# A change to a kernel

A Trainium2 kernel in Tile. Each change is traced through the code before it is run; then its result is given, and at the end why.

## The inputs

From the reference program:

~~~python
D_MODEL = 1024
BATCH = 1
SEQ = 512
DEPTH = 2
HEAD_DIM = 64
A_WIDTH = D_MODEL // 2
A_HEADS = A_WIDTH // HEAD_DIM
CHUNK = 128
B_WIDTH = D_MODEL // 2
CONV_WIDTH = 31
IN_WIDTH = 2 * A_WIDTH + 2 * B_WIDTH
ATTN_HEADS = D_MODEL // HEAD_DIM
DILATED_PATTERNS = ((128, 1), (512, 4), (2048, 16))
BLOCK = 128
ROPE_THETA = 10000.0
D_FF = 2816
FFN_CONV_WIDTH = 3
EPS = 1e-6
NEG = -1e30
NSA_Q_HEADS = 6
NSA_KV_HEADS = 2
NSA_HPG = NSA_Q_HEADS // NSA_KV_HEADS
NSA_WIDTH = NSA_Q_HEADS * HEAD_DIM
N_BRANCH = 3
NSA_KV_COLS = N_BRANCH * 2 * NSA_KV_HEADS * HEAD_DIM
CMP_BLOCK = 32
CMP_STRIDE = 16
CMP_HIDDEN = 64
SEL_BLOCK = 64
SEL_TOP_N = 16
WINDOW = 512
FORCE_SCORE = 1.0e4
GLA_HEADS = 6
GLA_DK = 32
GLA_DV = 64
GLA_WIDTH = GLA_HEADS * GLA_DV
GLA_GATE_RANK = 16
GLA_GATE_NORM = 16.0
GLA_CHUNK = 64
POOL_WINDOWS = (2, 4, 8, 16)
POOL_GROUPS = 4
POOL_GROUP = 64
POOL_WIDTH = POOL_GROUPS * POOL_GROUP
MIX_WIDTH = NSA_WIDTH + GLA_WIDTH + POOL_WIDTH
D_FF_2 = 4 * D_MODEL
def setup_inputs(seed=0):
    out = dict(first_inputs(seed))
    for name, value in second_inputs(seed + 1).items():
        if name != "x":
            out[name + "_2"] = value
    return out
def setup_inputs(seed=0):
    import zlib
    import numpy as np
    out = dict(_drawn_inputs(seed))
    spreads = {}
    factors = {'even_norm_g': 2.928,
     'even_b_in': 2.966,
     'even_v_ln_g': 8.0,
     'even_v_ln_b': 8.0,
     'even_b_s': 5.792,
     'even_conv_ln_g': 4.707,
     'even_conv_ln_b': 5.315,
     'odd_norm_g': 8.0,
     'ffn_norm_g': 2.909,
     'ffn_conv_b': 2.888,
     'cmp_pos_2': 22.687,
     'gla_b_gate_2': 8.0,
     'gla_norm_g_2': 23.32,
     'pool_scale_2': 22.406,
     'cmp_w1_2': 2.687}
    for name, (base, spread) in spreads.items():
        noise = np.random.default_rng([zlib.crc32(name.encode()), seed]).standard_normal(out[name].shape)
        drawn = base * np.exp(spread * noise) if base else spread * noise
        out[name] = jnp.asarray(drawn.astype(out[name].dtype))
    for name, factor in factors.items():
        out[name] = (out[name] * factor).astype(out[name].dtype)
    return out
~~~

## The kernel

This version passes the check below. Parts that the changes do not touch are left out, as marked.

~~~python
from collections import deque
from contextlib import ExitStack
import numpy as np
import concourse.bass as bass
import concourse.tile as tile
from concourse import mybir
from concourse._compat import with_exitstack
F32 = mybir.dt.float32
F32R = mybir.dt.float32r
AF = mybir.ActivationFunctionType
OP = mybir.AluOpType
S = 512
D = 1024
NT = 4
FF = 2816
FG1 = [(0, 11), (11, 22)]
FG2 = [(0, 11), (11, 22), (22, 32)]
ALPHA = 4.0 ** 0.25
BIG = 1.0e30
DUMP = None
def _seq_down(n):
    s = [(m, k) for m in (0, 1) for k in range(n - 1)]
    s += [(0, n - 1), (1, n - 1)]
    return s + [(m, k) for m in range(2, 8) for k in range(n)]
def _seq_out(early, late):
    s = [(m, k) for m in range(4) for k in early]
    s += [(m, k) for m in range(4) for k in late]
    return s + [(m, k) for m in range(4, 8) for k in early + late]
SEQ_EOUT = _seq_out([0, 1, 2, 3], [4, 5, 6, 7])
SEQ_WO = _seq_out([0, 1, 2, 3, 4, 5], [6, 7])
SEQ_OUT2 = _seq_out([0, 1, 6, 7], [3, 4, 5, 2])
_NQ, _NKV, _GATE, _GQ, _GK, _GV, _GLR, _GOG, _PU = 0, 384, 1152, 1170, 1362, 1554, 1938, 1954, 2338
def _r(a, n):
    return list(range(a, a + n))
# ... lines 35 to 41 left out
T_CMPK, T_CMPV, T_SLCK, T_WINK, T_Q, T_GQA, T_GKA, T_GB, T_PU, T_OG = 0, 1, 2, 3, 4, 7, 8, 9, 10, 12
def _rope_order(base):
    o = []
    for h in range(2):
        b = base + 64 * h
        o += _r(b, 16) + _r(b + 32, 16) + _r(b + 16, 16) + _r(b + 48, 16)
    return o
def _pack(w, pieces, per):
    out = []
    for i in range(0, len(pieces), per):
        out.append(np.concatenate([w[k * 128:(k + 1) * 128][:, cols] for k, cols in pieces[i:i + per]], axis=1))
    width = max(b.shape[1] for b in out)
    res = np.zeros((len(out), 128, width), w.dtype)
    for i, b in enumerate(out):
        res[i, :, :b.shape[1]] = b
    return res
def _sel(c):
    return slice(c[0], c[-1] + 1) if c == list(range(c[0], c[-1] + 1)) else c
def _weights(inp):
    segs = []
    def add(name, w, pieces, per=8):
        pieces = [(k, _sel(c)) for k, c in pieces]
        w = np.asarray(w)
        width = w[:1][:, pieces[0][1]].shape[1]
        segs.append((name, _pack(w, pieces, per), width, per, len(pieces)))
    def cols(m):
        return _r(m * 128, 128)
# ... lines 69 to 74 left out
    def ffn(l):
        up, dn = inp["ffn_w_up"][l], inp["ffn_w_down"][l]
        for g, (a, b) in enumerate(FG1):
            add(f"up{l}{g}", up, [(k, _r(FF * s + 128 * j, 128)) for j in range(a, b) for s in range(2) for k in K8])
            add(f"dn{l}{g}", dn, [(a + k, cols(m)) for m, k in _seq_down(b - a)])
# ... lines 80 to 100 left out
    def add(name, a):
        nonlocal n
        a = np.ascontiguousarray(a, dtype=np.float32)
        where[name] = n
        parts.append(a)
        n += a.shape[1]
    def cm(v):
        return np.asarray(v).reshape(-1, 128).T
    def pad(a):
        z = np.zeros((128, a.shape[1]), np.float32)
        z[:a.shape[0]] = a
        return z
# ... lines 113 to 122 left out
    for l in range(2):
        add(f"fw{l}", np.asarray(inp["ffn_conv_w"][l]).T.reshape(44, 128, 3).transpose(1, 0, 2).reshape(128, 132))
        add(f"fb{l}", cm(inp["ffn_conv_b"][l]))
        bg = np.asarray(inp["gla_b_gate_2"][l])
        add(f"bgA{l}", bg[:128, None])
        add(f"bgB{l}", np.concatenate([bg[128:], bg[128:]])[:, None])
        add(f"gg{l}", cm(inp["gla_norm_g_2"][l]))
        add(f"ps{l}", cm(inp["pool_scale_2"][l]))
        for nm in ("ln1_g", "ln1_b", "ln2_g", "ln2_b"):
            add(f"{nm}{l}", cm(inp[nm + "_2"][l]))
    add("eps6", np.full((128, 1), 1e-6))
    add("eps5", np.full((128, 1), 1e-5))
    sg = np.full((128, 1), 1.0 / 16.0)
    sg[64:] = -1.0 / 16.0
    add("sgn", sg)
    iw = np.zeros((128, 2))
    iw[:64, 0], iw[64:, 0], iw[:64, 1], iw[64:, 1] = 1 / 2, 1 / 4, 1 / 8, 1 / 16
    add("iw", iw)
    t = np.arange(16)
    ic = np.zeros((128, 2, 16))
    for g, wd in enumerate((2, 4, 8, 16)):
        ic[64 * (g % 2):64 * (g % 2) + 64, g // 2] = 1.0 / np.minimum(t + 1, wd)
    add("ic", ic.reshape(128, 32))
    return np.concatenate(parts, axis=1), where
def _rope_tab(theta_inv, rows_x1, rows_x2):
    ang = (np.arange(S, dtype=np.float32)[:, None] * theta_inv[None, :]).astype(np.float32)
    cos, sin = np.cos(ang).astype(np.float32), np.sin(ang).astype(np.float32)
    c, s = np.ones((128, S), np.float32), np.zeros((128, S), np.float32)
    for h in range(2):
        for i in range(len(theta_inv)):
            a, b = 64 * h + rows_x1[i], 64 * h + rows_x2[i]
            c[a], c[b] = cos[:, i], cos[:, i]
            s[a], s[b] = sin[:, i], -sin[:, i]
    return np.stack([c, s])
def _tables():
    half = np.arange(32, dtype=np.float32)
    inv1 = np.float32(10000.0) ** (-half / np.float32(32))
    r1 = [(i if i < 16 else 16 + i) for i in range(32)]
    r2 = [r + 16 for r in r1]
    rope1 = _rope_tab(inv1.astype(np.float32), r1, r2)
    h8 = np.arange(8, dtype=np.float32)
    inv2 = np.float32(500000.0) ** (-h8 * np.float32(2.0) / np.float32(16))
    rope2 = _rope_tab(inv2.astype(np.float32), list(range(8)), list(range(8, 16)))
    i = np.arange(128)[:, None]
    j = np.arange(128)[None, :]
    def lnc(d):
        dist = d * 128 + i - j
        c = ((dist >= 0) & (dist <= 128)).astype(int) + ((dist >= 0) & (dist % 4 == 0)) + ((dist >= 0) & (dist % 16 == 0))
        return np.where(c > 0, 8.0 * np.log(np.maximum(c, 1)), -BIG)
    m1 = np.concatenate([lnc(2), lnc(2), lnc(1), lnc(0)], axis=1)
    tri = np.where(j <= i, 0.0, -BIG)
    m2 = np.concatenate([np.zeros((128, 384)), tri], axis=1)
    tok = np.arange(S).reshape(4, 128)
    n = np.arange(31)
    mc = np.where((16 * n + 31)[None, None, :] <= tok[:, :, None], 0.0, -BIG)
    mcmp = np.full((128, 4, 32), -BIG)
    mcmp[:, :, :31] = mc.transpose(1, 0, 2)
    misc = np.concatenate([
        np.eye(128), np.ones((128, 128)), np.kron(np.eye(2), np.ones((64, 64))),
        mcmp.reshape(128, 128),
        (j >= i).astype(np.float64),
        np.tile((np.arange(64)[None, :] >= np.arange(64)[:, None]).astype(np.float64), (2, 1)),
    ], axis=1)
    sc = np.ones((128, S))
    sc[:, ::64] = 0.0
    tabs = np.stack([rope1[0], rope1[1], rope2[0], rope2[1], m1, m2, sc]).astype(np.float32)
    return tabs, misc.astype(np.float32)
def pack(inp):
    inp = {k: np.asarray(v) for k, v in inp.items()}
    arrays = {}
    segs = _weights(inp)
    for name, a, *_ in segs:
        arrays["w_" + name] = a
    arrays["xT"] = np.ascontiguousarray(inp["x"][0].T.reshape(8, 128, S))
    cols, where = _columns(inp)
    arrays["cols"] = cols
    arrays["tabs"], arrays["misc"] = _tables()
    arrays["wsT"] = inp["even_w_s"][0].transpose(2, 0, 1).reshape(128, 1024)
    rows = np.stack([inp["even_b_in"][0][512:1024], inp["even_v_ln_g"][0], inp["even_v_ln_b"][0]])
    arrays["vrows"] = rows
    arrays["b_s"] = inp["even_b_s"][0]
    arrays["cw1"] = inp["cmp_w1_2"].reshape(2, 2, 16, 128, 64).transpose(0, 1, 3, 2, 4).reshape(2, 2, 128, 1024)
    arrays["cw2"] = inp["cmp_w2_2"]
    arrays["cpos"] = inp["cmp_pos_2"].reshape(2, 2, 16, 128).transpose(0, 1, 3, 2)
    g2 = inp["gla_w_gate2_2"]
    arrays["wg2"] = np.concatenate([g2, g2[:, :, 128:]], axis=2)
    arrays["pw"] = inp["pool_w_2"]
    plan = [(name, width, per, n) for name, _, width, per, n in segs]
    return {k: np.ascontiguousarray(v) for k, v in arrays.items()}, plan, where
@with_exitstack
def tile_kernel(ctx, tc, aps, out, plan, where, dump=None):
    nc = tc.nc
    V, A, G, T = nc.vector, nc.scalar, nc.gpsimd, nc.tensor
    ctx.enter_context(tc.manual_schedule())
    res = ctx.enter_context(tc.tile_pool(name="res", bufs=1))
    pp = ctx.enter_context(tc.tile_pool(name="pp", bufs=1, space=bass.MemoryType.PSUM))
    def f(ap):
        return ap.bitcast(F32)
    def page(name, n=512, dt=F32):
        return res.tile([128, n], dt, name=name)
    NSTG, NHI, LD, LS = 4, 3, 4, 1
    stg = [page(f"stg{i}", 1024) for i in range(NSTG)]
    wlo = [page(f"wlo{i}", 1024, F32R) for i in range(NHI)]
    whi = [page(f"whi{i}", 1024, F32R) for i in range(NHI)]
    X = [page(f"x{i}") for i in range(8)]
    XH, XL, MH, ML = {}, {}, {}, {}
    cst = res.tile([128, aps["cols"].shape[1]], F32, name="cst")
    misc = res.tile([128, aps["misc"].shape[1]], F32, name="misc")
    rope_c, rope_s, mask = page("rope_c"), page("rope_s"), page("mask")
    rstd, sqacc = page("rstd"), page("sqacc")
    small = page("small", 64)
    NSCR = 54
    scr = deque(range(NSCR))
    slot, names = {}, [0]
    def new_page(dt):
        i = scr.popleft()
        names[0] += 1
        p = res.tile([128, 512], dt, name=f"pg{names[0]}", tag=f"pg{i}")
        slot[id(p)] = (i, p)
        return p
    banks = deque(pp.tile([128, 512], F32, name=f"bank{i}") for i in range(8))
    ident = misc[:, 0:128]
    ones = misc[:, 128:256]
    bones = misc[:, 256:384]
    mcmp = misc[:, 384:512].rearrange("p (i n) -> p i n", i=4)
    tri_st = misc[:, 512:640]
    tri64 = misc[:, 640:704]
    def col(name, i=0):
        return cst[:, where[name] + i:where[name] + i + 1]
    done = set()
    fast, slow, wait = [], [], deque()
    MAXSLOW = [2]
    def spawn(g):
        fast.append(g)
    def queue(g):
        wait.append(g)
    def step(lst):
        for g in list(lst):
            try:
                next(g)
            except StopIteration:
                lst.remove(g)
    def pump():
        step(fast)
        while wait and len(slow) < MAXSLOW[0]:
            slow.append(wait.popleft())
        step(slow)
    def drain():
        n = 0
        while fast or slow or wait:
            pump()
            n += 1
            assert n < 100000, "stuck"
    def until(*flags):
        while not all(f in done for f in flags):
            yield
    def need(flag):
        n = 0
        while flag not in done:
            pump()
            n += 1
            assert n < 100000, f"stuck on {flag}"
    def take(n, dt=F32):
        while len(scr) < n:
            yield
        return [new_page(dt) for _ in range(n)]
    def grab(n, dt=F32):
        k = 0
        while len(scr) < n:
            pump()
            k += 1
            assert k < 100000, "no page"
        return [new_page(dt) for _ in range(n)]
    def give(*ps):
        for p in ps:
            scr.append(slot.pop(id(p))[0])
    held = {"dense": 0, "task": 0}
    owner = {}
    NDENSE, NTASK = 5, 4
    def hold(who):
        b = banks.popleft()
        held[who] += 1
        owner[id(b)] = who
        return b
    def bank_task():
        while not banks or held["task"] >= NTASK:
            yield
        return hold("task")
    def bank_now():
        k = 0
        while not banks or held["dense"] >= NDENSE:
            pump()
            k += 1
            assert k < 100000, "no bank"
        return hold("dense")
    def free_bank(b):
        held[owner[id(b)]] -= 1
        banks.append(b)
    def drop(*dicts):
        for d in dicts:
            give(*d.values())
            d.clear()
    blocks, first_piece = [], []
    pieces = []
    for name, width, per, n in plan:
        nb = -(-n // per)
        for b in range(nb):
            cnt = min(per, n - b * per)
            for i in range(cnt):
                pieces.append((len(blocks), i * width, width))
            blocks.append((name, b, cnt * width))
    wpos = {"dma": 0, "split": 0, "piece": 0, "block": -1}
    def load(i):
        nm, b, w = blocks[i]
        nc.sync.dma_start(stg[i % NSTG][:, :w], aps["w_" + nm][b][:, :w])
        wpos["dma"] = i + 1
    def w_next():
        bi, off, width = pieces[wpos["piece"]]
        wpos["piece"] += 1
        if bi != wpos["block"]:
            wpos["block"] = bi
            while wpos["split"] <= min(bi + LS, len(blocks) - 1):
                i = wpos["split"]
                if wpos["dma"] <= i:
                    load(i)
                w = blocks[i][2]
                s, h = stg[i % NSTG][:, :w], whi[i % NHI][:, :w]
                A.copy(h, s)
                V.tensor_tensor(wlo[i % NHI][:, :w], s, f(h), OP.subtract)
                wpos["split"] += 1
            while wpos["dma"] <= min(bi + LD, len(blocks) - 1):
                load(wpos["dma"])
        return whi[bi % NHI][:, off:off + width], wlo[bi % NHI][:, off:off + width]
    def mm3(o, lh, ll, rh, rl, start, stop):
        T.matmul(o, lh, rh, start=start, stop=False, skip_group_check=True)
        T.matmul(o, lh, rl, start=False, stop=False, skip_group_check=True)
        T.matmul(o, ll, rh, start=False, stop=stop, skip_group_check=True)
# ... lines 360 to 376 left out
    def dense_n(width, flag, on_done):
        bk = [bank_now() for _ in range(NT)]
        for k in range(8):
            need(flag(k))
            wh, wl = w_next()
            for t in range(NT):
                sl = slice(t * 128, (t + 1) * 128)
                mm3(bk[t][:, :width], XH[k][:, sl], XL[k][:, sl], wh, wl, k == 0, k == 7)
            pump()
        for t in range(NT):
            on_done(t, bk[t])
    def split(h, l, src):
        A.copy(h, src)
        V.tensor_tensor(l, src, f(h), OP.subtract)
    def rms_part(tag, m, g):
        XH[m], XL[m] = yield from take(2, F32R)
        A.activation(XH[m], X[m], AF.Identity, scale=g)
        dst = sqacc if m == 0 else (yield from take(1))[0]
        A.activation(dst, X[m], AF.Square)
        yield
        V.scalar_tensor_tensor(XL[m], X[m], g, f(XH[m]), OP.mult, OP.subtract)
        if m:
            G.tensor_tensor(sqacc, sqacc, dst, OP.add)
            give(dst)
        done.add((tag, m))
    def rms_rstd(tag, nat=False):
        yield from until(*[(tag, m) for m in range(8)])
        yield
        yield
# ... lines 406 to 425 left out
        def ev(m, b):
            def go():
                V.tensor_tensor(X[m], X[m], b, OP.add)
                free_bank(b)
                if last:
                    yield from rms_part(tag, m, col(gname, m))
                return
                yield
            spawn(go())
# ... lines 435 to 463 left out
    def dbg(name, tiles):
        if dump and name in dump:
            drain()
            for i, t in enumerate(tiles):
                nc.sync.dma_start(aps["dbg_" + name][i], t)
    def even():
# ... lines 470 to 473 left out
        with tc.tile_pool(name="even", bufs=1) as ep:
            ws = ep.tile([128, 1024], F32, name="ws")
            nc.gpsimd.dma_start(ws, aps["wsT"])
            vrow = ep.tile([128, 1536], F32, name="vrow")
            nc.gpsimd.dma_start(vrow, aps["vrows"].rearrange("a n -> (a n)").partition_broadcast(128))
            bs = ep.tile([128, 4, 128], F32, name="bs")
            for h in range(8):
                nc.gpsimd.dma_start(bs[64 * (h % 2):64 * (h % 2) + 64, h // 2, :], aps["b_s"][h].partition_broadcast(64))
            hp = [ep.tile([128, 544], F32, name=f"hp{j}") for j in range(4)]
# ... lines 483 to 486 left out
            C, U, VN, E = {}, {}, {}, {}
            def zb_done(m, b):
                j, s = divmod(m, 2)
                def go():
                    yield from until((tag, "rstd"))
                    p, = yield from take(1)
                    V.tensor_tensor(p, b, rstd, OP.mult)
                    free_bank(b)
                    E[m] = p
                    yield
                    if s == 1:
                        A.activation(p, p, AF.Sigmoid, bias=col("b_in", 12 + j))
                        yield
                        V.scalar_tensor_tensor(hp[j][:, 32:544], E[m - 1], col("b_in", 8 + j), p, OP.add, OP.mult)
                        give(E[m - 1], p)
                        queue(conv(j))
                spawn(go())
            def conv(j):
                c, = yield from take(1)
                C[j] = c
                w0 = where["cw"] + 31 * j
                V.tensor_scalar(c, hp[j][:, 2:514], cst[:, w0:w0 + 1], col("cb", j), OP.mult, OP.add)
                for tap in range(1, 31):
                    V.scalar_tensor_tensor(c, hp[j][:, 2 + tap:514 + tap], cst[:, w0 + tap:w0 + tap + 1], c, OP.mult, OP.add)
                    if tap % 2 == 0:
                        yield
                done.add(("conv", j))
            def conv_out():
                yield from until(*[("conv", j) for j in range(4)])
                rs, = yield from take(1)
                yield from ln_stats([C[j] for j in range(4)], 4, 512, "eps6", rs)
                for j in range(4):
                    V.tensor_tensor(C[j], C[j], rs, OP.mult)
                    A.activation(C[j], C[j], AF.Silu, scale=col("clg", j), bias=col("clb", j))
                    yield
                    MH[4 + j], ML[4 + j] = yield from take(2, F32R)
                    split(MH[4 + j], ML[4 + j], C[j])
                    give(C[j])
                    done.add(("mix", 4 + j))
                    yield
                give(rs)
            def v_done(t, b):
                def go():
                    yield from until((tag, "rstd"))
                    p, = yield from take(1)
                    VN[t] = p
                    V.scalar_tensor_tensor(p, b, small[:, 2 * t:2 * t + 1], vrow[:, 0:512], OP.mult, OP.add)
                    free_bank(b)
                    A.activation(p, p, AF.Gelu_apprx_tanh)
                    yield
                    st = small[:, 8 + 8 * t:16 + 8 * t]
                    V.bn_stats(st[:, 0:6], p)
                    V.bn_aggr(st[:, 6:8], st[:, 0:6])
                    A.activation(st[:, 0:1], st[:, 7:8], AF.Sqrt, bias=col("eps6"))
                    yield
                    V.reciprocal(st[:, 0:1], st[:, 0:1])
                    V.tensor_scalar(p, p, st[:, 6:7], st[:, 0:1], OP.subtract, OP.mult)
                    V.tensor_tensor(p, p, vrow[:, 512:1024], OP.mult)
                    V.tensor_tensor(p, p, vrow[:, 1024:1536], OP.add)
                    done.add(("v", t))
                spawn(go())
            def u_done(j, b):
                def go():
                    p, = yield from take(1)
                    V.tensor_tensor(p, b, rstd, OP.mult)
                    free_bank(b)
                    A.activation(p, p, AF.Gelu_apprx_tanh, bias=col("b_in", j))
                    yield
                    yield from until(*[("v", t) for t in range(NT)])
                    mb = yield from bank_task()
                    for c in range(NT):
                        for e in range(2):
                            h = 2 * j + e
                            T.matmul(mb[64 * e:64 * e + 64, c * 128:(c + 1) * 128], VN[c][:, h * 64:h * 64 + 64],
                                     ws[:, h * 128:(h + 1) * 128], start=True, stop=True, skip_group_check=True)
                    yield
                    q, = yield from take(1)
                    q3 = q.rearrange("p (c t) -> p c t", c=4)
                    V.tensor_tensor(q3, mb.rearrange("p (c t) -> p c t", c=4),
                                    bs[:, j, None, :].to_broadcast([128, 4, 128]), OP.add)
                    free_bank(mb)
                    V.tensor_tensor(q, q, p, OP.mult)
                    yield
                    MH[j], ML[j] = yield from take(2, F32R)
                    split(MH[j], ML[j], q)
                    give(p, q)
                    done.add(("mix", j))
                spawn(go())
            xf = lambda k: (tag, k)
            dense_t([(m, k) for m in range(8) for k in range(8)], XH, XL, xf, zb_done)
            queue(conv_out())
            dense_n(512, xf, v_done)
            dense_t([(m, k) for m in range(4) for k in range(8)], XH, XL, xf, u_done)
            drop(XH, XL)
            dense_t(SEQ_EOUT, MH, ML, lambda k: ("mix", k), residual("f0", "ffn_g0"))
            drain()
            drop(VN, MH, ML)
        for k in range(8):
            done.discard(("mix", k))
    def ffn(l, nxt, gname, nat):
        tag = f"f{l}"
        with tc.tile_pool(name=f"ffn{l}", bufs=1) as fp:
            NU = 4
            up = [fp.tile([128, 516], F32, name=f"up{i}") for i in range(NU)]
            for t in up:
                G.memset(t[:, 0:4], 0.0)
            ctr = [0]
            for gi, (a, b_) in enumerate(FG1):
                E = {}
                def up_done(m, b, a=a, E=E, gi=gi):
                    j, s = divmod(m, 2)
                    ch = (a + j) + 22 * s
                    w0 = where[f"fw{l}"] + 3 * ch
                    def go():
                        yield from until((tag, "rstd"))
                        u = up[ctr[0] % NU]
                        ctr[0] += 1
                        V.tensor_tensor(u[:, 4:516], b, rstd, OP.mult)
                        free_bank(b)
                        c, = yield from take(1)
                        A.activation(c, u[:, 4:516], AF.Identity, scale=cst[:, w0 + 2:w0 + 3], bias=col(f"fb{l}", ch))
                        yield
                        V.scalar_tensor_tensor(c, u[:, 3:515], cst[:, w0 + 1:w0 + 2], c, OP.mult, OP.add)
                        V.scalar_tensor_tensor(c, u[:, 2:514], cst[:, w0:w0 + 1], c, OP.mult, OP.add)
                        if s == 0:
                            A.activation(c, c, AF.Silu)
                            E[j] = c
                            done.add((tag, gi, "g", j))
                        else:
                            yield from until((tag, gi, "g", j))
                            V.tensor_tensor(c, c, E[j], OP.mult)
                            yield
                            MH[j], ML[j] = yield from take(2, F32R)
                            split(MH[j], ML[j], c)
                            give(c, E[j])
                            done.add((tag, gi, j))
                    spawn(go())
                n = b_ - a
                dense_t([(m, k) for m in range(2 * n) for k in range(8)], XH, XL, lambda k: (tag, k), up_done)
                if gi == len(FG1) - 1:
                    drop(XH, XL)
                dense_t(_seq_down(n), MH, ML, lambda k, gi=gi: (tag, gi, k),
                        residual(nxt, gname, gi == len(FG1) - 1, nat))
                drop(MH, ML)
            drain()
    def attention(q, k, vsel, scale, gate, O, o_ap):
        pg = (yield from take(3)) + (yield from take(6, F32R))
        P = [pg[1][:, 384:512], pg[2][:, 0:256], pg[1][:, 0:384], pg[0]]
        st = pg[2][:, 256:272]
        for i in (3, 2, 1, 0):
            w = (i + 1) * 128
            b = yield from bank_task()
            T.matmul(b[:, :w], q[:, i * 128:(i + 1) * 128], k[:, :w], start=True, stop=True)
            yield
            V.tensor_tensor_reduce(P[i], b[:, :w], mask[:, 512 - w:], 1.0, -3.0e38, OP.add, OP.max, st[:, i:i + 1])
            free_bank(b)
            V.tensor_scalar(st[:, 4 + i:5 + i], st[:, i:i + 1], -scale, None, OP.mult)
            A.activation(P[i], P[i], AF.Exp, bias=st[:, 4 + i:5 + i], scale=scale, accum_out=st[:, 8 + i:9 + i])
        yield
        V.reciprocal(st[:, 12:16], st[:, 8:12])
        if gate is not None:
            V.tensor_tensor(st[:, 12:16], st[:, 12:16], gate, OP.mult)
        for i in (3, 2, 1, 0):
            V.tensor_scalar(P[i], P[i], st[:, 12 + i:13 + i], None, OP.mult)
        yield
        PT = {}
        for gi, grp in enumerate(((0,), (1, 3), (2,))):
            b = yield from bank_task()
            c = 0
            hi, lo = pg[3 + gi], pg[6 + gi]
            for j in grp:
                PT[j] = (hi[:, c:c + 512 - 128 * j], lo[:, c:c + 512 - 128 * j])
                for i in range(j, 4):
                    T.transpose(b[:, c:c + 128], P[i][:, j * 128:(j + 1) * 128], ident)
                    c += 128
            yield
            A.copy(hi[:, :c], b[:, :c])
            V.tensor_tensor(lo[:, :c], b[:, :c], f(hi[:, :c]), OP.subtract)
            free_bank(b)
        yield
        if O["bank"] is None:
            O["bank"] = yield from bank_task()
        ob = o_ap(O["bank"])
        for j in range(4):
            vh, vl = vsel(j)
            ph, pl = PT[j]
            o = ob[:, j * 128:512]
            T.matmul(o, vh, ph, start=O["n"] == 0, stop=False, skip_group_check=True)
            T.matmul(o, vh, pl, start=False, stop=False, skip_group_check=True)
            O["n"] += 1
            T.matmul(o, vl, ph, start=False, stop=O["left"] == 1 and j == 3, skip_group_check=True)
        O["left"] -= 1
        give(*pg)
    def rope(b, cosx, sinx, shuf, dst, tmp):
        V.tensor_tensor(tmp, b, sinx, OP.mult)
        V.tensor_tensor(dst, b, cosx, OP.mult)
        V.stream_shuffle(tmp, tmp, shuf)
        V.tensor_tensor(dst, dst, tmp, OP.add)
    def odd():
        tag = "o"
        nc.gpsimd.dma_start(rope_c, aps["tabs"][0])
        nc.gpsimd.dma_start(rope_s, aps["tabs"][1])
        nc.gpsimd.dma_start(mask, aps["tabs"][4])
        shuf = _r(16, 16) + _r(0, 16)
        QK = {}
        def tabs():
            yield from until((tag, "rstd"))
            V.tensor_tensor(rope_c, rope_c, rstd, OP.mult)
            V.tensor_tensor(rope_s, rope_s, rstd, OP.mult)
            done.add((tag, "tabs"))
        spawn(tabs())
        VHd, VLd = {}, {}
        VH = lambda t, g: VHd[t, g]
        VL = lambda t, g: VLd[t, g]
        heads = [0]
        def v_done(g):
            def cb(t, b):
                def go():
                    yield from until((tag, "rstd"))
                    sc = small[:, 2 * t:2 * t + 1]
                    VHd[t, g], VLd[t, g] = yield from take(2, F32R)
                    A.activation(VH(t, g), b, AF.Copy, scale=sc)
                    yield
                    V.scalar_tensor_tensor(VL(t, g), b, sc, f(VH(t, g)), OP.mult, OP.subtract)
                    free_bank(b)
                    done.add(("vo", t, g))
                spawn(go())
            return cb
        def head(p, e, O):
# ... lines 716 to 718 left out
            rows = slice(64 * e, 64 * e + 64)
            yield from until(*[("vo", t, g) for t in range(4)])
            yield from attention(q[rows], k[rows],
                                 lambda j: (VH(j, g)[:, c * 64:c * 64 + 64], VL(j, g)[:, c * 64:c * 64 + 64]),
# ... lines 723 to 735 left out
        def qk_done(m, b):
            p, s = divmod(m, 2)
            def go():
                yield from until((tag, "tabs"))
                while heads[0] > 3:
                    yield
                d, t = yield from take(2)
                rope(b, rope_c, rope_s, shuf, d, t)
                free_bank(b)
                give(t)
                if s == 0:
                    QK[p] = [d]
                else:
                    QK[p].append(d)
                    heads[0] += 2
                    queue(head(p, 0, dict(bank=None, n=0, left=1)))
                    queue(head(p, 1, dict(bank=None, n=0, left=1)))
# ... lines 753 to 762 left out
    def layer2(l, lp):
        tag = f"h{l}"
        cw1 = lp.tile([128, 2, 1024], F32, name="cw1")
        cw2 = lp.tile([64, 128], F32, name="cw2")
        cpos = lp.tile([128, 32], F32, name="cpos")
        wg2 = lp.tile([16, 256], F32, name="wg2")
        pw = lp.tile([128, 256], F32, name="pw")
# ... lines 770 to 783 left out
        nat = lp.tile([128, 4, 48], F32, name="nat")
        kend = lp.tile([128, 4, 192], F32, name="kend")
        kct = lp.tile([128, 64], F32, name="kct")
        vcb = lp.tile([64, 128], F32, name="vcb")
        V.memset(vcb, 0.0)
        shuf = _r(8, 8) + _r(0, 8) + _r(16, 16)
        VH, VL, GV = grab(4, F32R), grab(4, F32R), grab(4)
# ... lines 791 to 795 left out
        MIXH, MIXL = MH, ML
        def na_done(t, b):
            def go():
                for br in range(2):
                    src = b[:, 128 * br:128 * br + 128].rearrange("p (g c) -> p g c", g=2)
                    dh = VH[t][:, 192 * br:192 * br + 256].rearrange("p (g c) -> p g c", g=2)[:, :, 0:64]
                    dl = VL[t][:, 192 * br:192 * br + 256].rearrange("p (g c) -> p g c", g=2)[:, :, 0:64]
                    A.copy(dh, src)
                    V.tensor_tensor(dl, src, f(dh), OP.subtract)
                A.copy(nat[:, t, 18:34], b[:, 274:290])
                A.activation(nat[:, t, 0:18], b[:, 256:274], AF.Sigmoid)
                free_bank(b)
                done.add((tag, "na", t))
                return
                yield
            spawn(go())
        def nb_done(t, b):
            def go():
                A.copy(GV[t][:, 0:384], b[:, 0:384])
                free_bank(b)
                done.add((tag, "gv", t))
                return
                yield
            spawn(go())
        GL = {}
        def gla_gates():
            yield from until(*[(tag, "na", t) for t in range(4)])
            b = yield from bank_task()
            for t in range(4):
# ... lines 825 to 857 left out
        QS = 32.0 ** -0.5
        def gla_in(m, b):
            def go():
                yield from until((tag, "gates"))
                if m == T_GQA:
                    GL["qA"], = yield from take(1)
                    V.scalar_tensor_tensor(GL["qA"], b, QS, GL["eA"], OP.mult, OP.mult)
                    free_bank(b)
                elif m == T_GKA:
                    V.tensor_tensor(GL["iA"], b, GL["iA"], OP.mult)
                    V.tensor_tensor(GL["kA"], b, GL["kA"], OP.mult)
                    free_bank(b)
                else:
                    GL["qB"], GL["iB"] = yield from take(2)
                    V.scalar_tensor_tensor(GL["qB"][0:64], b[0:64], QS, GL["eB"][0:64], OP.mult, OP.mult)
                    V.tensor_tensor(GL["iB"][0:64], b[64:128], GL["eB"][64:128], OP.mult)
                    V.tensor_tensor(GL["kB"][64:128], b[64:128], GL["kB"][64:128], OP.mult)
                    free_bank(b)
                    queue(gla_main())
                done.add((tag, "gla", m))
            spawn(go())
        def gla_main():
            yield from until(*[(tag, "gla", m) for m in (T_GQA, T_GKA, T_GB)])
            yield from until(*[(tag, "gv", t) for t in range(4)])
            for t in range(4):
                b = yield from bank_task()
                T.transpose(b[:, 0:128], GL["kA"][:, 128 * t:128 * t + 128], ident)
                T.transpose(b[:, 128:192], GL["kB"][64:128, 128 * t:128 * t + 128], ident[64:128, 64:128])
                yield
                A.copy(kend[:, t, :], b[:, 0:192])
                free_bank(b)
            give(GL["kA"], GL["kB"])
            sA, sB = yield from take(2)
            for c in range(8):
                if c < 7:
                    t, hf = divmod(c, 2)
                    rows = slice(64 * hf, 64 * hf + 64)
                    b = yield from bank_task()
                    T.matmul(b[:, 0:256], kend[rows, t, 0:128], GV[t][rows, 0:256], start=True, stop=True, skip_group_check=True)
                    T.matmul(b[0:64, 256:384], kend[rows, t, 128:192], GV[t][rows, 256:384], start=True, stop=True,
                             skip_group_check=True)
                    yield
                    for h in range(6):
                        s, e, hr = (sA, GL["eA"], slice(32 * h, 32 * h + 32)) if h < 4 else (
                            sB, GL["eB"], slice(32 * (h - 4), 32 * (h - 4) + 32))
                        dst = s[hr, 64 * (c + 1):64 * (c + 1) + 64]
                        src = b[hr, 64 * h:64 * h + 64]
                        if c == 0:
                            V.tensor_copy(dst, src)
                        else:
                            V.scalar_tensor_tensor(dst, s[hr, 64 * c:64 * c + 64], e[hr, 64 * c + 63:64 * c + 64], src,
                                                   OP.mult, OP.add)
                    free_bank(b)
                    yield
            at = yield from take(4)
            for h in range(6):
                q, kk, hr = (GL["qA"], GL["iA"], slice(32 * h, 32 * h + 32)) if h < 4 else (
                    GL["qB"], GL["iB"], slice(32 * (h - 4), 32 * (h - 4) + 32))
                b = yield from bank_task()
                for c in range(8):
                    t, hf = divmod(c, 2)
                    ck = slice(64 * c, 64 * c + 64)
                    T.matmul(b[64 * hf:64 * hf + 64, 64 * t:64 * t + 64], kk[hr, ck], q[hr, ck],
                             start=True, stop=True, skip_group_check=True, tile_position=(hr.start, 64 * hf))
                yield
                V.tensor_tensor(at[h // 2][:, 256 * (h % 2):256 * (h % 2) + 256].rearrange("p (t c) -> p t c", t=4),
                                b[:, 0:256].rearrange("p (t c) -> p t c", t=4),
                                tri64[:, None, :].to_broadcast([128, 4, 64]), OP.mult)
                free_bank(b)
            for p in range(3):
                o, sq = yield from take(2)
                for hf in range(2):
                    rows = slice(64 * hf, 64 * hf + 64)
                    ob = yield from bank_task()
                    for e in range(2):
                        h = 2 * p + e
                        q, s, hr = (GL["qA"], sA, slice(32 * h, 32 * h + 32)) if h < 4 else (
                            GL["qB"], sB, slice(32 * (h - 4), 32 * (h - 4) + 32))
                        for t in range(4):
                            c = 2 * t + hf
                            oc = ob[64 * e:64 * e + 64, 64 * t:64 * t + 64]
                            T.matmul(oc, GV[t][rows, 64 * h:64 * h + 64], at[p][rows, 256 * e + 64 * t:256 * e + 64 * t + 64],
                                     start=True, stop=c == 0, skip_group_check=True, tile_position=(64 * hf, 64 * e))
                            if c:
                                T.matmul(oc, s[hr, 64 * c:64 * c + 64], q[hr, 64 * c:64 * c + 64], start=False, stop=True,
                                         skip_group_check=True, tile_position=(hr.start, 64 * e))
                    yield
                    half = lambda x: x.rearrange("p (t hf c) -> p hf t c", t=4, hf=2)[:, hf]
                    A.activation(half(sq), ob[:, 0:256].rearrange("p (t c) -> p t c", t=4), AF.Square)
                    V.tensor_copy(half(o), ob[:, 0:256].rearrange("p (t c) -> p t c", t=4))
                    free_bank(ob)
                b = yield from bank_task()
                T.matmul(b, bones, sq, start=True, stop=True)
                yield
                A.activation(sq, b, AF.Sqrt, scale=1.0 / 64.0, bias=col("eps6"))
                free_bank(b)
                V.reciprocal(sq, sq)
                V.tensor_tensor(o, o, sq, OP.mult)
                give(sq)
                yield from until((tag, "og", p))
                V.scalar_tensor_tensor(o, o, col(f"gg{l}", p), GL["og", p], OP.mult, OP.mult)
                yield
                MIXH[3 + p], MIXL[3 + p] = yield from take(2, F32R)
                split(MIXH[3 + p], MIXL[3 + p], o)
                give(o, GL["og", p])
                done.add(mixf(3 + p))
            give(sA, sB, *at)
            give(GL["qA"], GL["qB"], GL["iA"], GL["iB"], GL["eA"], GL["eB"])
        def og_in(p, b):
            def go():
                GL["og", p], = yield from take(1)
                A.activation(GL["og", p], b, AF.Silu)
                free_bank(b)
                done.add((tag, "og", p))
                return
                yield
            spawn(go())
        def pu_in(i, b):
            def go():
                u, s, s2 = [lp.tile([128, 528], F32, name=f"pl{i}{n}", tag=f"pl{n}") for n in range(3)]
                for z in (u, s, s2):
                    G.memset(z[:, 0:16], 0.0)
                A.copy(u[:, 16:528], b)
                free_bank(b)
                yield
                hl = slice(64, 128)
                p, = yield from take(1)
                V.tensor_tensor(s[:, 16:528], u[:, 16:528], u[:, 15:527], OP.add)
                if i == 0:
                    V.tensor_tensor(s2[hl, 16:528], s[hl, 16:528], s[hl, 14:526], OP.add)
                    V.tensor_copy(s2[0:64, 16:528], s[0:64, 16:528])
                    w = s2
                else:
                    V.tensor_tensor(s2[:, 16:528], s[:, 16:528], s[:, 14:526], OP.add)
                    yield
                    V.tensor_tensor(s[:, 16:528], s2[:, 16:528], s2[:, 12:524], OP.add)
                    V.tensor_tensor(s2[hl, 16:528], s[hl, 16:528], s[hl, 8:520], OP.add)
                    V.tensor_copy(s2[0:64, 16:528], s[0:64, 16:528])
                    w = s2
                V.scalar_tensor_tensor(p, w[:, 16:528], col("iw", i), u[:, 16:528], OP.mult, OP.subtract)
                ic = cst[:, where["ic"] + 16 * i:where["ic"] + 16 * i + 16]
                V.tensor_tensor(p[:, 0:16], w[:, 16:32], ic, OP.mult)
                V.tensor_tensor(p[:, 0:16], p[:, 0:16], u[:, 16:32], OP.subtract)
                yield
                bb = yield from bank_task()
                T.matmul(bb, pw[:, 128 * i:128 * i + 128], p, start=True, stop=True)
                yield
                A.activation(p, bb, AF.Copy, scale=col(f"ps{l}", i))
                free_bank(bb)
                yield
                MIXH[6 + i], MIXL[6 + i] = yield from take(2, F32R)
                split(MIXH[6 + i], MIXL[6 + i], p)
                give(p)
                done.add(mixf(6 + i))
            spawn(go())
        NS = {}
        def compress(s, t2):
            g16 = yield from take(2)
            gt = [p.rearrange("p (r g n) -> p r g n", r=8, g=2) for p in g16]
            for g in range(2):
                for hf in range(2):
                    src = t2[g][:, 16 * hf:16 * hf + 496].rearrange("p (n r two) -> p r n two", n=31, two=2)[:, :, :, 0]
                    V.tensor_tensor(gt[hf][:, :, g, 0:31], src,
                                    cpos[:, 16 * s + 8 * hf:16 * s + 8 * hf + 8].unsqueeze(2).to_broadcast([128, 8, 31]), OP.add)
            give(*t2)
            yield
            b = yield from bank_task()
            for rr in range(16):
                T.matmul(b[0:64, 0:62].rearrange("p (g n) -> p g n", g=2), cw1[:, s, 64 * rr:64 * rr + 64],
                         gt[rr // 8][:, rr % 8, :, 0:31], start=rr == 0, stop=rr == 15)
                if rr % 4 == 3:
                    yield
            hid = g16[0]
            A.activation(hid[0:64, 0:62], b[0:64, 0:62], AF.Gelu_apprx_tanh)
            free_bank(b)
            yield
            b = yield from bank_task()
            if s == 0:
                T.matmul(b[0:64, 0:62], cw2[:, 0:64], hid[0:64, 0:62], start=True, stop=True)
                yield
                A.copy(kct[0:64, 0:31], b[0:64, 0:31])
                A.copy(kct[64:128, 0:31], b[0:64, 31:62])
            else:
                for g in range(2):
                    T.matmul(b[0:31, 64 * g:64 * g + 64], hid[0:64, 31 * g:31 * g + 31], cw2[:, 64:128], start=True, stop=True,
                             skip_group_check=True)
                yield
                for g in range(2):
                    A.copy(vcb[32 * g:32 * g + 31, 64 * g:64 * g + 64], b[0:31, 64 * g:64 * g + 64])
            free_bank(b)
            give(*g16)
            done.add((tag, "cmp", s))
        def kv_in(m, b):
            def go():
                if m == T_CMPV:
                    src = b
                else:
                    d, t = yield from take(2)
                    rope(b, rope_c, rope_s, shuf, d, t)
                    free_bank(b)
                    give(t)
                    src = d
                yield
                if m in (T_CMPK, T_CMPV):
                    t2 = yield from take(2)
                    for g in range(2):
                        A.copy(t2[g][0:64, :], src[64 * g:64 * g + 64, :])
                        A.copy(t2[g][64:128, 0:511], src[64 * g:64 * g + 64, 1:512])
                        V.memset(t2[g][64:128, 511:512], 0.0)
                    if m == T_CMPV:
                        free_bank(b)
                    else:
                        give(src)
                    queue(compress(0 if m == T_CMPK else 1, t2))
                else:
                    NS[m] = src
                    if m >= T_Q:
                        queue(nsa(m - T_Q))
            spawn(go())
        def nsa(t):
            q = NS[T_Q + t]
            O = dict(bank=None, n=0, left=5)
            gates = lambda g, br: nat[:, :, (g * 9 + t * 3 + br)]
            yield from until((tag, "cmp", 0), (tag, "cmp", 1))
            bg = [(yield from bank_task()), (yield from bank_task())]
            b4 = [b[:, 0:128].rearrange("p (i n) -> p i n", i=4) for b in bg]
            for g in range(2):
                rows = slice(64 * g, 64 * g + 64)
                for i in range(4):
                    T.matmul(b4[g][:, i, 0:31], q[rows, 128 * i:128 * i + 128], kct[rows, 0:31], start=True, stop=True,
                             skip_group_check=True)
            pc, pt = yield from take(2)
            yield
            p3 = pc[:, 0:256].rearrange("p (i g n) -> p i g n", i=4, g=2)
            for g in range(2):
                V.tensor_tensor(p3[:, :, g, 0:31], b4[g][:, :, 0:31], mcmp[:, :, 0:31], OP.add)
                free_bank(bg[g])
            V.memset(p3[:, :, :, 31:32], -BIG)
            f3 = pc[:, 0:256].rearrange("p (x n) -> p x n", x=8)
            mx, tm, sm = pc[:, 256:264], pc[:, 264:272], pc[:, 272:280]
            V.tensor_reduce(mx, f3, mybir.AxisListType.X, OP.max)
            V.tensor_scalar(tm, mx, -0.1 * BIG, None, OP.is_gt)
            V.tensor_tensor(mx, mx, tm, OP.mult)
            V.tensor_tensor(f3, f3, mx.unsqueeze(2).to_broadcast([128, 8, 32]), OP.subtract)
# ... lines 1102 to 1123 left out
            def head(g, br):
                kk = NS[(T_SLCK, T_WINK)[br]]
                rows = slice(64 * g, 64 * g + 64)
                base = 192 * br + 64 * g
                yield from until(*[(tag, "na", tt) for tt in range(4)])
                yield from attention(q[rows], kk[rows], lambda j: (VH[j][:, base:base + 128], VL[j][:, base:base + 128]),
                                     0.125, gates(g, 1 + br), O, lambda bk: bk)
# ... lines 1131 to 1143 left out
        def t_done(m, b):
            if m in (T_GQA, T_GKA, T_GB):
                gla_in(m, b)
            elif m in (T_PU, T_PU + 1):
                pu_in(m - T_PU, b)
            elif m >= T_OG:
                og_in(m - T_OG, b)
            else:
                kv_in(m, b)
# ... lines 1153 to 1158 left out
        LN = ln_block(f"m{l}", f"ln1_g{l}", f"ln1_b{l}")
# ... lines 1160 to 1178 left out
        def ev(m, b):
            def go():
                V.scalar_tensor_tensor(X[m], X[m], ALPHA, b, OP.mult, OP.add)
                free_bank(b)
                cnt[0] += 1
                if cnt[0] == 8:
                    spawn(fin())
                return
                yield
            spawn(go())
# ... lines 1189 to 1193 left out
                def go():
                    c, = yield from take(1)
                    A.activation(c, b, AF.Relu)
                    free_bank(b)
                    yield
                    V.tensor_tensor(c, c, c, OP.mult)
                    yield
                    MH[j], ML[j] = yield from take(2, F32R)
                    split(MH[j], ML[j], c)
                    give(c)
                    done.add((tag, gi, j))
                spawn(go())
            def part(m, b, first=gi == 0):
                def go():
                    if first:
                        V.scalar_tensor_tensor(X[m], X[m], ALPHA, b, OP.mult, OP.add)
                    else:
                        V.tensor_tensor(X[m], X[m], b, OP.add)
                    free_bank(b)
                    return
                    yield
                spawn(go())
            cnt = [0]
            def last(m, b, cnt=cnt):
                def go():
                    V.tensor_tensor(X[m], X[m], b, OP.add)
                    free_bank(b)
                    cnt[0] += 1
                    if cnt[0] == 8:
                        spawn(fin())
                    return
                    yield
                spawn(go())
# ... lines 1227 to 1246 left out
    def final_norm():
        for m in range(8):
            V.tensor_tensor(X[m], X[m], rstd, OP.mult)
            V.tensor_scalar(X[m], X[m], col("fin_g", m), None, OP.mult)
            XH[m], XL[m] = grab(2, F32R)
            split(XH[m], XL[m], X[m])
            done.add(("h0", m))
# ... lines 1254 to 1265 left out
    for l in range(2):
        with tc.tile_pool(name=f"l2{l}", bufs=1) as lp:
# ... lines 1268 to 1271 left out
def kernel(**inputs):
# ... lines 1273 to 1280 left out
    for name, a in packed.items():
        arrays[f"in_{name}_dram"] = a
        aps[name] = nc.dram_tensor(f"in_{name}_dram", a.shape, _mybir.dt.from_np(a.dtype), kind="ExternalInput").ap()
    out = nc.dram_tensor("out_0_dram", (8, 128, S), _mybir.dt.from_np(_np.dtype("float32")), kind="ExternalOutput").ap()
# ... lines 1285 to 1290 left out
~~~

## The check

Each version is built for the chip and then run in the instruction-level simulator with its race detector on. The run must end, and the outputs must be finite and agree with the reference within bounds. A version can fail by a data race, a semaphore race, a deadlock, NaN or inf, wrong values, a read of memory that it has not written, or a refusal by the build. The simulator fills memory that was never written with NaN and refuses most reads of bytes that still belong to an earlier tile. Tile gives a tile its slot at its first write; tiles of one tag take their slots in the order in which the code first writes them, while other ready work may be reordered; a deadlock over slots is found when the kernel is built. The race detector takes semaphore waits and drains, with what follows from them, as order. Queue order serves between TensorE's matmuls and transposes, except in the row-tile case below; on another engine it does not order a compute instruction's write after an earlier compute instruction's read, whatever the distance. It also counts as data races, when nothing orders them, two engines on one PSUM bank and 32-partition quadrant, reads included; two matmuls from different row tiles of one tiling mode into one bank and quadrant; and two Pool instructions in which different Q7 cores both read or both write the same 16 partitions, the cores being counted from each operand's start partition. A wait on an engine's compute instruction covers its earlier compute instructions. Most reads of SBUF or PSUM bytes last written under another tensor's name are refused, padding included.

## Change 1, to the kernel above

~~~diff
--- before.py
+++ after.py
@@ -220,7 +220,7 @@
         return ap.bitcast(F32)
     def page(name, n=512, dt=F32):
         return res.tile([128, n], dt, name=name)
-    NSTG, NHI, LD, LS = 4, 3, 4, 1
+    NSTG, NHI, LD, LS = 4, 4, 5, 2
     stg = [page(f"stg{i}", 1024) for i in range(NSTG)]
     wlo = [page(f"wlo{i}", 1024, F32R) for i in range(NHI)]
     whi = [page(f"whi{i}", 1024, F32R) for i in range(NHI)]
@@ -231,7 +231,7 @@
     rope_c, rope_s, mask = page("rope_c"), page("rope_s"), page("mask")
     rstd, sqacc = page("rstd"), page("sqacc")
     small = page("small", 64)
-    NSCR = 54
+    NSCR = 50
     scr = deque(range(NSCR))
     slot, names = {}, [0]
     def new_page(dt):
~~~

### Trace

1. Hunk 1 sets `NHI` 3→4, `LD` 4→5, `LS` 1→2 and keeps `NSTG` 4. It touches the lists `whi` and `wlo` (a fourth [128,1024] F32R page each) and the `i % NHI` and `i % NSTG` indices in `load` and `w_next`. Hunk 2 sets `NSCR` 54→50, so tags pg50 to pg53 vanish from `scr`. No PSUM bank, shape or explicit semaphore is altered.

2. Space. Each new page is 1024×4 = 4096 bytes per partition, two of them 8192. Four `[128, 512]` pages fewer give 4×2048 = 8192 back. The net is 0 bytes, so the res pool is as large as before and H by space closes.

3. Staging ring. Does a load overwrite a block not yet split? First trip, bi=0: `while wpos["split"] <= min(bi + LS, ...)` runs i=0,1,2, each loaded by `if wpos["dma"] <= i` and then split by `A.copy(h, s)` and `V.tensor_tensor(wlo...)`. Then dma runs 3,4,5: slots 3,0,1. Slots 0 and 1 held blocks 0 and 1, whose splits are already written in the code.
Middle, bi=10: split 12 from slot 0, then load 15 into slot 3, last block 11, split at bi=9. Unsplit blocks are 13,14,15 in slots 1,2,3. Before the change three were outstanding as well. The last trips are cut by `len(blocks) - 1`, and no index passes the end.

4. Split ring. Does split bi+2 overwrite weights still to be read? Slot (bi+2)%4 held block bi-2; with bi=10, block 12 goes to slot 0, formerly block 8. The pieces are taken in order, so block 8's last piece was handed out before block 9's first. In `dense_n`, `mm3` follows `w_next` at once. The old distance was bi+1-3 = bi-2, the same. Live are 9,10,11,12 in slots 1,2,3,0. `dense_t` is left out, so how long it keeps a returned slice is unseen, but its allowance has not shrunk. At bi=0, slots 0,1,2 are filled before the return of `whi[0]`.

5. Ordering of these accesses. The A copy and V subtract into a reused slot follow TensorE reads, and the DMA into `stg` follows the A and V reads. All are ordinary tile accesses, so Tile makes the waits; nothing is in a critical section. A `whi` page is written by A before V reads `f(h)`, and both before TensorE. That closes B and G for the fourth slots.

6. Page starvation in FFN. Can 50 pages block? XH and XL hold 16, MH and ML up to 22 for n=11, so 38. That leaves 12 for `c` and `E[j]`, two per column pair in flight. At the last group `drop(XH, XL)` comes before the down product, and `rms_part` rebuilds 16 beside 22, plus a few `dst`. It fits. A long stall at `c, = yield from take(1)` would let `up[ctr[0] % NU]` be rewritten, but 12 spare pages make that unlikely.

7. Even. XH/XL 16, VN 4, C 4, one `rs`, u's p and q 8, conv's MH/ML 8 (each then giving a C back): about 41 plus `ln_stats` pages (left out). Later MH[j] pairs are paid for by `give(p, q)`. It closes.

8. Odd. `attention` takes 3 and then 6, with two slow tasks by `MAXSLOW`. XH/XL 16, V of one g 8, QK up to 6, MH growing by 2 per pair. With four pairs done: 16+8+8+6 = 38, leaving 12: one attention of 9 fits, a second holds 3 and waits. The holder gives 9 back and the waiter is earlier in `slow` than a new head, so it gets its 6. With both g of V alive 16+16+8+6 = 46 leaves 4, which would be too few unless an attention already holds its pages. When V, QK and XH are given back lies in lines left out (`odd`, `head`), so this cannot be settled here.

9. Layer 2. VH, VL, GV 12, NS 5, GL 8 falling to 6, og 3, sA/sB/at 6, o/sq 2, pool MH 4: 38 after XH is dropped, leaving 12, enough for one attention and the two MH pages of `gla_main`. With XH still held the slow tasks queue; the og callbacks keep banks, of which five are allowed, so emission can finish and free 16. `mlp2` repeats step 6's 16 and 22 pages.

10. Weighing. The ring arithmetic holds with the old distances and the space sum is exactly neutral. The remaining danger is a stuck page wait in odd, which would be a deadlock found at build. The riskiest new access is the split into `whi[(bi+2) % 4]`, closed by the in-order `pieces` and the unchanged distance to block bi-2. The forecast is a pass, with D as the alternative.

Verdict before the run: it passes the check (chance of passing: 68 in 100).

### Result

The version deadlocked.

~~~text
DeadlockException: Deadlock detected!
Tile pl10_8873 (needed by I-8876, InstMemset from kernel.py::979) is waiting for a slot of tag 'pl0' of pool 'l20' (bufs=1); all of that tag's slots are held by pl00_8804.
If the tiles on a line above must be live at the same time, raise bufs= for their tag or give some of them another tag.
  line 1285, in kernel: with _tile.TileContext(nc) as tc:
~~~

## Trying a fix

The message says that `pl10_8873`, first written by a memset in `pu_in`, waits for the one `pl0` slot, held by `pl00_8804`. In `pu_in(0)`, `u`, `s` and `s2` are written before `p, = yield from take(1)`. If no page is free, `pu_in(1)` can emit its memsets first; the remaining reads of the first `u` then follow a memset that waits for their release. `NSCR` 50 likely exposed this. A repair can keep page waits out of shared tile lifetimes. A separate `u` per call still frees its bank at once; `s` and `s2` can start after the page arrives and be used without a yield, whichever call gets it first. The FFN likewise writes shared `up` before waiting for `c`; its take moves up and its inner yield goes.

~~~diff
--- before.py
+++ after.py
@@ -600,11 +600,10 @@
                     def go():
                         yield from until((tag, "rstd"))
+                        c, = yield from take(1)
                         u = up[ctr[0] % NU]
                         ctr[0] += 1
                         V.tensor_tensor(u[:, 4:516], b, rstd, OP.mult)
                         free_bank(b)
-                        c, = yield from take(1)
                         A.activation(c, u[:, 4:516], AF.Identity, scale=cst[:, w0 + 2:w0 + 3], bias=col(f"fb{l}", ch))
-                        yield
                         V.scalar_tensor_tensor(c, u[:, 3:515], cst[:, w0 + 1:w0 + 2], c, OP.mult, OP.add)
                         V.scalar_tensor_tensor(c, u[:, 2:514], cst[:, w0:w0 + 1], c, OP.mult, OP.add)
@@ -975,7 +974,6 @@
         def pu_in(i, b):
             def go():
-                u, s, s2 = [lp.tile([128, 528], F32, name=f"pl{i}{n}", tag=f"pl{n}") for n in range(3)]
-                for z in (u, s, s2):
-                    G.memset(z[:, 0:16], 0.0)
+                u = lp.tile([128, 528], F32, name=f"pl{i}0", tag=f"plu{i}")
+                G.memset(u[:, 0:16], 0.0)
                 A.copy(u[:, 16:528], b)
                 free_bank(b)
@@ -983,4 +981,7 @@
                 hl = slice(64, 128)
                 p, = yield from take(1)
+                s, s2 = [lp.tile([128, 528], F32, name=f"pl{i}{n}", tag=f"pl{n}") for n in (1, 2)]
+                for z in (s, s2):
+                    G.memset(z[:, 0:16], 0.0)
                 V.tensor_tensor(s[:, 16:528], u[:, 16:528], u[:, 15:527], OP.add)
                 if i == 0:
@@ -990,5 +991,4 @@
                 else:
                     V.tensor_tensor(s2[:, 16:528], s[:, 16:528], s[:, 14:526], OP.add)
-                    yield
                     V.tensor_tensor(s[:, 16:528], s2[:, 16:528], s2[:, 12:524], OP.add)
                     V.tensor_tensor(s2[hl, 16:528], s[hl, 16:528], s[hl, 8:520], OP.add)
~~~

Each `u` has its own slot, and every use of shared `s` and `s2` is emitted in one uninterrupted step, so neither call can split the other's lifetime. The layer pool grows by 528 times 4, or 2112 bytes per partition; the printed tiles suggest that this fits, but left-out tiles may leave less room. The FFN can hold banks longer while waiting for `c`, though its 12 spare pages make starvation unlikely. Another hidden page-related fault remains possible. Chance of passing: 73 in 100.

The patched version passed the check.

The pass confirms that separating the two `u` slots and emitting the uses of `s` and `s2` without a yield cures the deadlock with 50 pages kept; the patched version was not run on a chip. It gives up 2112 bytes per partition of layer space and the interleaving at the removed yields. FFN callbacks now keep their banks while waiting for `c`. No run tested the `pu_in` hunks or the FFN hunk alone, so the need for the FFN hunk is not proven.

## Why change 1 failed

The check's slot rule decides the case: a tile takes its slot at its first write, and a slot is free again only after the last use of the tile that holds it. The report fits an order in which the uses that `pu_in(0)` writes later stay behind the second call's memset, so the wait cannot end.

Before the change nothing but the page supply protected these lines. With 54 pages, the page was likely free in time, so `pu_in(0)` wrote its last use before `pu_in(1)` began. No run changed `NSCR` alone, so the part of the smaller pool is inferred from the code.

On a chip. The build stops while the instructions are being ordered, so no program exists and nothing reaches a chip.

The trace in hindsight. Step 9 went wrong. It counted "pool MH 4" for layer 2 but never opened `pu_in`, and wrote "With XH still held the slow tasks queue". It took a late page for mere delay and looked only at slow tasks and the og callbacks. Yet `pu_in` goes through `spawn`, so its wait had to be traced too. Its count also leaves out the page `p` of `pu_in` and the pages that `compress` and `nsa` take.

Its own figures pointed there: 12+5+6+3+6+2+4 = 38, and with XH and XL's 16 that makes 54, the old `NSCR`, four above the new one. Whether all are live at once is not shown, but the slack deserved a test.

Step 6 saw this kind of hazard at `up[ctr[0] % NU]` and did not carry it to tagged tiles.

Step 10's alternative, a stuck page wait in `odd`, is another fault: `need`, `bank_now` or `drain` would end in its assert. The patched version keeps 50 pages and built, so it does not have it. The ring and space sums of steps 2 to 4 hold.

To carry over. When a change shrinks a page pool that generators wait on, look at each wait standing between the first write and the last use of a tile whose tag is shared with other generators, and ask whether they can first-write more tiles of that tag during the wait than it has slots left.
